# A change to a kernel

A Trainium2 kernel in raw Bass. Each change is traced through the code before it is run; then its result is given, and at the end why.

## The inputs

From the reference program:

~~~python
D_MODEL = 1024
BATCH = 1
SEQ = 256
DEPTH = 2
GRID_W = 64
ROPE_THETA = 10000.0
EPS = 1e-6
Q_BLOCK = 128
MLA_HEADS = 8
MLA_Q_LORA = 256
MLA_KV_LORA = 128
MLA_NOPE = 64
MLA_ROPE = 32
MLA_V = 64
MLA_QK = MLA_NOPE + MLA_ROPE
GQA_HEADS = 8
GQA_KV_HEADS = 2
GQA_HEAD_DIM = 64
POOL_WINDOWS = (2, 4, 8, 16)
POOL_GROUPS = 4
POOL_GROUP = 128
POOL_WIDTH = POOL_GROUPS * POOL_GROUP
N_BRANCH = 3
MLA_OUT = MLA_HEADS * MLA_V
GQA_OUT = GQA_HEADS * GQA_HEAD_DIM
D_FF = 2816
CONV_W = 3
IN_SIZES = (MLA_Q_LORA, MLA_KV_LORA, MLA_ROPE,
            GQA_HEADS * GQA_HEAD_DIM, GQA_KV_HEADS * GQA_HEAD_DIM, GQA_KV_HEADS * GQA_HEAD_DIM,
            POOL_WIDTH, N_BRANCH * D_MODEL)
IN_WIDTH = (MLA_Q_LORA + MLA_KV_LORA + MLA_ROPE
            + (GQA_HEADS + 2 * GQA_KV_HEADS) * GQA_HEAD_DIM
            + POOL_WIDTH + N_BRANCH * D_MODEL)
PLE_DIM = 256
HEAD_DIM = 64
DIFF_HEADS = 4
DSA_HEADS = 8
IDX_HEADS = 8
IDX_DIM = 64
TOPK_MAX = 256
N_GROUPS = 4
D_EXPERT = 256
def setup_inputs(seed=0):
    out = dict(first_inputs(seed))
    for name, value in second_inputs(seed + 1).items():
        if name != "x":
            out[name + "_2"] = value
    return out
def setup_inputs(seed=0):
    import zlib
    import numpy as np
    out = dict(_drawn_inputs(seed))
    spreads = {}
    factors = {'mla_q_norm_g': 2.944,
     'mla_q_head_g': 2.921,
     'mla_k_head_g': 2.713,
     'gqa_q_head_g': 3.018,
     'gqa_k_head_g': 2.96,
     'ffn_conv_b': 2.801,
     'diff_subln_g_2': 8.0,
     'ln1_g_2': 2.866,
     'ln1_b_2': 2.937,
     'b_route_group_2': 8.0,
     'b_route_expert_2': 8.0,
     'ln2_g_2': 3.539,
     'ln2_b_2': 3.038}
    for name, (base, spread) in spreads.items():
        noise = np.random.default_rng([zlib.crc32(name.encode()), seed]).standard_normal(out[name].shape)
        drawn = base * np.exp(spread * noise) if base else spread * noise
        out[name] = __import__('jax').numpy.asarray(drawn.astype(out[name].dtype))
    for name, factor in factors.items():
        out[name] = (out[name] * factor).astype(out[name].dtype)
    return out
~~~

## The kernel

This version passes the check below. Parts that the changes do not touch are left out, as marked.

~~~python
from contextlib import ExitStack
import numpy as np
import concourse.bass as bass
from concourse import mybir
F32 = mybir.dt.float32
F32R = mybir.dt.float32r
I32 = mybir.dt.int32
ACT = mybir.ActivationFunctionType
ALU = mybir.AluOpType
AX_X = mybir.AxisListType.X
P = 128
S = 256
T = S // P
D = 1024
KD = D // P
# ... lines 16 to 20 left out
GQA_H, GQA_KV, HD = 8, 2, 64
# ... lines 22 to 31 left out
DIFF_H, DSA_H, IDX_H = 4, 8, 8
# ... lines 33 to 41 left out
C_GA = C_IW + IDX_H
C_ATT = C_GA
RING = 3
CHUNK = 2048
CAP = 32
BE = P // CAP
QE = 4
QB = QE // BE
NQ = N_E // QE
KX = 512 // (QE * CAP)
NX = KD // KX
# ... lines 53 to 57 left out
FFN_TURN = (6, 2, (1, 1, 2, 2, 0, 0))
# ... lines 59 to 74 left out
class LayerSignals:
    SHARED = ("dve_chain", "hi_ready", "lo_ready", "chunk_used")
# ... lines 77 to 85 left out
class Chain:
    def __init__(self, eng, done):
        self.eng, self.done, self.n, self.i, self.per = eng, done, 0, None, 0
    def __call__(self, ins):
        self.n += 1
        ins.then_inc(self.done, 1)
        self.eng.wait_ge(self.done, later(self.n, self.i, self.per))
# ... lines 93 to 98 left out
class Lots:
    def __init__(self, order, filled, drained, before=None):
        count = list(before.count) if before else [0] * len(filled)
        self.count = count
        self.filled_s, self.drained_s, self.use = filled, drained, {}
        for name, lot in order:
            self.use[name] = (lot, count[lot])
            count[lot] += 1
    def claim(self, pe, name, i=None, per=0):
        self.wait_before(pe, name, i, per)
        return self.use[name][0]
    def filled(self, name):
        return self.filled_s[self.use[name][0]]
    def drained(self, name):
        return self.drained_s[self.use[name][0]]
    def wait_filled(self, eng, name, i=None, per=0):
        lot, n = self.use[name]
        eng.wait_ge(self.filled_s[lot], later(n + 1, i, per))
        return lot
    def wait_before(self, eng, name, i=None, per=0):
        lot, n = self.use[name]
        if n:
            eng.wait_ge(self.drained_s[lot], later(n, i, per))
    def wait_drained(self, eng, name, i=None, per=0):
        lot, n = self.use[name]
        eng.wait_ge(self.drained_s[lot], later(n + 1, i, per))
class Stream:
    def __init__(self, K, L, names, widths, ends, loads, turn, free_after, wide_from=None, fourth=None,
                 by_pool=(), before=None):
        self.K, self.L, self.names, self.width, self.ends = K, L, names, widths, ends
# ... lines 129 to 132 left out
        self.landed, self.ready, self.used, self.before = {}, {}, {}, {}
        self.raw_slot, self.raw_free = {}, {}
        slot, ready, used = (list(before.slots), before.chunks, before.uses) if before else ([0] * (RING + 1), 0, 0)
        last = [None] * RING
        wide = self.at[wide_from] if wide_from else len(names)
        for j, n in enumerate(names):
# ... lines 139 to 144 left out
            ready += 1
            self.landed[n], self.ready[n], self.before[n] = slot[raw], ready, last[r]
            self.raw_slot[n] = raw
            self.raw_free[n] = (self.ready[last[r]] if last[r] else 0) if q < RING else ready - 4
# ... lines 149 to 152 left out
        self.slots, self.chunks, self.uses = slot, ready, used
        self.ring = RING if wide_from is None else RING + 1
        self.next_hi = self.next_lo = 0
        self.by_pool = by_pool
# ... lines 157 to 165 left out
    def wait_used(self, eng, name, i=None):
        if name in self.ends:
            lot = self.L.use[self.ends[name]][0]
# ... lines 169 to 174 left out
    def split_hi(self, act, name, i=None):
        K, r, n = self.K, self.slot(name), self.columns(name)
        act.wait_ge(self.arrived(name), later(self.landed[name], i, 16 * self.turn_chunks // self.ring))
        for other in self.free_after.get(name, [self.before[name]] if self.before[name] else []):
            if other in self.at:
                self.wait_used(act, other, i)
            else:
                self.L.wait_filled(act, other, i, self.turn_lots[self.L.use[other][0]])
        act.activation(K.hi[:, r, 0:n], self.raw(name)[:, 0:n], ACT.Copy).then_inc(K.sig["hi_ready"], 1)
    def split_lo(self, dve, name, i=None):
        K, r, n = self.K, self.slot(name), self.columns(name)
        dve.wait_ge(K.sig["hi_ready"], later(self.ready[name], i, self.turn_chunks))
        dve.tensor_tensor(K.lo[:, r, 0:n], self.raw(name)[:, 0:n], K.hi[:, r, 0:n].bitcast(F32),
                          ALU.subtract).then_inc(K.sig["lo_ready"], 1)
    def hi_to(self, act, name, n=0):
        while self.next_hi <= min(self.at[name] + n, len(self.names) - 1):
            if self.names[self.next_hi]:
                self.split_hi(act, self.names[self.next_hi])
            self.next_hi += 1
    def lo_to(self, dve, name, n=0):
        while self.next_lo <= min(self.at[name] + n, len(self.names) - 1):
            chunk = self.names[self.next_lo]
            if chunk and chunk not in self.by_pool:
                self.lo_in_order(dve, chunk, self.names[self.next_lo - 1] in self.by_pool)
            self.next_lo += 1
    def lo_by_pool(self, pool):
        for chunk in self.by_pool:
            self.lo_in_order(pool, chunk, self.names[self.at[chunk] - 1] not in self.by_pool)
    def lo_in_order(self, eng, chunk, after_other):
        if after_other and self.ready[chunk] > 1:
            eng.wait_ge(self.K.sig["lo_ready"], self.ready[chunk] - 1)
        self.split_lo(eng, chunk)
    def parts(self, pe, name, i=None):
        K, r = self.K, self.slot(name)
        pe.wait_ge(K.sig["lo_ready"], later(self.ready[name], i, self.turn_chunks))
        return K.hi[:, r, :], K.lo[:, r, :]
    def done(self, last, name):
        if name not in self.ends:
            last.then_inc(self.K.sig["chunk_used"], 1)
# ... lines 214 to 234 left out
        self.ps = [ctx.enter_context(nc.psum_tensor(f"lot{n}", [P, 2, 512], F32)) for n in range(4)]
    def signals(self, sig):
        self.sig = sig
        self.landed = [sig[f"landed{r}"] for r in range(RING + 1)]
        self.filled = [sig[f"filled{n}"] for n in range(6)]
# ... lines 240 to 242 left out
        K = Layer()
        K.nc, K.A, K.ps = self.nc, self.A, self.ps
        K.raw, K.hi, K.lo, K.x, K.ident, K.stat = self.raw, self.hi, self.lo, self.x, self.ident, self.stat
        K.landed, K.filled, K.drained = self.landed, self.filled, self.drained
        K.sig = LayerSignals(self.sig, n)
# ... lines 248 to 255 left out
def token_product(K, ST, pe, out, xT, name, start, stop, k0, kn, n, tiles=range(T), c0=0, cn=None, i=None):
    w = [v[:, 0:kn * n].rearrange("p (k c) -> p k c", k=kn) for v in ST.parts(pe, name, i)]
    cn = n if cn is None else cn
    for t in tiles:
        for k in range(kn):
            last = mm3(pe, out(t), [v[:, k0 + k, t * P:(t + 1) * P] for v in xT],
                       [v[:, k, c0:c0 + cn] for v in w], start and k == 0, stop and k == kn - 1)
    return last
def project(K, L, ST, pe, name, chunks, n, xT, kn=4, turned=()):
    lot = L.claim(pe, name)
    for c, chunk in enumerate(chunks):
        for half in turned[c:c + 1] if len(chunks) > 1 else turned:
            L.wait_drained(pe, half)
        last = token_product(K, ST, pe, lambda t: K.ps[lot][:, t, 0:n], xT, chunk, c == 0, c == len(chunks) - 1,
                             c * kn, kn, n)
        ST.done(last, chunk)
    last.then_inc(L.filled(name), 1)
def transpose_x(K, L, pe, src, names, normed=None):
# ... lines 274 to 276 left out
        lot = L.claim(pe, name)
# ... lines 278 to 285 left out
def act_hi(K, L, act, name, dst, src=None):
    lot = L.wait_filled(act, name)
    act.activation(dst, flat(K.ps[lot][:, :, :]) if src is None else src(lot), ACT.Copy)\
       .then_inc(K.sig[f"hi_{name}"], 1)
def dve_lo(K, L, dve, name, dst, hi, src=None):
    lot = L.use[name][0]
# ... lines 292 to 294 left out
class Attention:
    def __init__(self, K, L, tag, units, q, k, v, scale, p, pt, mask=None, out=None, norms=None):
        self.K, self.L, self.tag, self.units = K, L, tag, units
# ... lines 298 to 313 left out
        lot = self.L.claim(pe, f"{self.tag}S{u}")
# ... lines 315 to 322 left out
        K, L, tag = self.K, self.L, self.tag
# ... lines 324 to 351 left out
        K = self.K
# ... lines 353 to 388 left out
    def seen(self, *tiles):
        if self.mask is None:
            return [[a for a in tiles]]
        return [[a[:, :, t, 0:n] for a in tiles] for t, n in enumerate(self.keys)]
# ... lines 393 to 406 left out
    def exps(self, act, u, last_turned=None):
        K, L, tag = self.K, self.L, self.tag
# ... lines 409 to 413 left out
        lot = L.use[f"{tag}S{u}"][0]
# ... lines 415 to 424 left out
        K, L, tag = self.K, self.L, self.tag
# ... lines 426 to 444 left out
        K, L, tag = self.K, self.L, self.tag
        neg = K.stat[:, 208:216].rearrange("p (b n) -> p b n", b=2)
        top = K.stat[:, 216:220]
        lot = L.wait_filled(dve, f"{tag}S{u}")
# ... lines 449 to 474 left out
        K, L, tag = self.K, self.L, self.tag
# ... lines 476 to 524 left out
def ffn_load(K, ST, sp, steps, source):
    def load(name, i=None):
        ST.may_load(sp, name, i)
        e = true_step(int(name[1:]), i)
        sp.dma_start(ST.raw(name).rearrange("p (k c) -> p k c", k=T if name[0] == "D" else KD),
# ... lines 530 to 538 left out
def ffn_pe(K, L, ST, pe, steps, xT, h):
    def hidden(e, i=None):
        lot = L.claim(pe, f"H{e}", i, 1)
        for bank, name in enumerate((f"G{e}", f"U{e}")):
            w = [v[:, 0:CHUNK].rearrange("p (k c) -> p k c", k=KD) for v in ST.parts(pe, name, i)]
            for f in range(2):
                for k in range(KD):
                    last = mm3(pe, K.ps[lot][:, bank, f * S:(f + 1) * S], [v[:, k, f * P:(f + 1) * P] for v in w],
                               [v[:, k, :] for v in xT], k == 0, k == KD - 1)
            ST.done(last, name)
# ... lines 549 to 637 left out
        last = dve.bn_stats(stats[:, t, c, :], K.x[:, t, c * 512:(c + 1) * 512])
    link(last)
def moments(K, dve, link):
    stats = K.stat[:, 176:200].rearrange("p (t c n) -> p t c n", t=T, c=2)
    both = K.stat[:, 226:230].rearrange("p (t n) -> p t n", t=T)
    for t in range(T):
        last = dve.bn_aggr(both[:, t, :], stats[:, t, :, :])
    link(last)
    return both[:, :, 0:1], both[:, :, 1:2]
# ... lines 647 to 668 left out
def moments_of(K, dve, link, t):
    both = K.stat[:, 226:230].rearrange("p (t n) -> p t n", t=T)
    link(dve.bn_aggr(both[:, t, :], K.stat[:, 176:200].rearrange("p (t c n) -> p t c n", t=T, c=2)[:, t, :, :]))
    return both[:, t, 0:1], both[:, t, 1:2]
# ... lines 673 to 687 left out
def transpose_tile(K, L, pe, src, name, t, normed):
    lot = L.claim(pe, name)
    dst = flat(K.ps[lot][:, :, :])
    for k in range(KD):
        if k % 4 == 0 and normed is not None:
            pe.wait_ge(normed, 2 * t + k // 4 + 1)
        last = pe.transpose(dst[:, k * P:(k + 1) * P], src[:, t, k * P:(k + 1) * P], K.ident[:, :])
    last.then_inc(L.filled(name), 1)
def by_feature(K, lot):
    return flat(K.ps[lot][:, :, :]).rearrange("p (k s) -> p k s", k=KD)
# ... lines 698 to 715 left out
class OneTiles:
    def __init__(self, K):
        K.base = K.floor
# ... lines 719 to 725 left out
        self.hT_hi = tile("hT_hi", [P, KD, S], F32R)
        self.hT_lo = tile("hT_lo", [P, KD, S], F32R)
# ... lines 728 to 760 left out
def block_one(K, M, layer):
    nc, A, sig, st = K.nc, K.A, K.sig, K.stat
# ... lines 763 to 773 left out
    L = Lots(order, K.filled, K.drained)
    ST = Stream(K, L, names, ONE_WIDTHS, ONE_ENDS | ffn_ends(FF_STEPS), {}, FFN_TURN, {},
                by_pool=())
    K.h = M.conv[:, 1, :, :]
    hT = (M.hT_hi, M.hT_lo)
# ... lines 779 to 827 left out
    with nc.Block() as block:
# ... lines 829 to 852 left out
        def _(pe):
            transpose_x(K, L, pe, M.tmp, ("xT0", "xT1"), sig["n1_normed"])
            project(K, L, ST, pe, "lat", ("lat0", "lat1"), LATENT, hT, turned=("xT0", "xT1"))
            project(K, L, ST, pe, "gkv", ("gkv",), 2 * GQA_KV * HD, hT, kn=KD)
            gq = L.claim(pe, "gq")
            last = token_product(K, ST, pe, lambda t: K.ps[gq][:, t, :], hT, "gq0", True, False, 0, 4, 512)
            ST.done(last, "gq0")
# ... lines 860 to 866 left out
            token_product(K, ST, pe, lambda t: K.ps[gq][:, t, :], hT, "gq1", False, True, 4, 4, 512)\
# ... lines 868 to 870 left out
            for name, chunk, n, k0, kn in (("q", "uq", MLA_H * MLA_QK, 0, 2), ("kv", "ukv", MLA_H * 2 * HD, 2, 1)):
                for t in range(T):
                    lot = L.claim(pe, f"{name}{t}")
                    for bank in range(2):
                        c0, cn = bank * 512, min(512, n - bank * 512)
                        last = token_product(K, ST, pe, lambda t: K.ps[lot][:, bank, 0:cn], cT, chunk, True, True,
                                             k0, kn, n, tiles=(t,), c0=c0, cn=cn)
                    last.then_inc(L.filled(f"{name}{t}"), 1)
            project(K, L, ST, pe, "pool", ("pool0", "pool1"), 512, hT)
# ... lines 880 to 884 left out
            project(K, L, ST, pe, "g4", ("g4a", "g4b"), 512, hT)
# ... lines 886 to 894 left out
            project(K, L, ST, pe, "g5", ("g5a", "g5b"), 512, hT)
# ... lines 896 to 903 left out
            project(K, L, ST, pe, "g2", ("g2a", "g2b"), 512, hT)
# ... lines 905 to 920 left out
            def gate_half(g, t, c):
                if c == 0:
                    L.claim(pe, f"g{g}t{t}")
                chunk = f"g{g}{'ab'[c]}"
                last = token_product(K, ST, pe, lambda t: K.ps[3][:, 1, :], hT, chunk, c == 0, c == 1,
                                     4 * c, 4, 512, tiles=(t,))
                if c == 1:
                    last.then_inc(L.filled(f"g{g}t{t}"), 1)
                elif t == 1:
                    ST.done(last, chunk)
            def branch_tile(name, t, xT):
                L.claim(pe, f"{name}t{t}")
                token_product(K, ST, pe, lambda t: K.ps[3][:, 1, :], xT, name, True, True, 0, 4, 512, tiles=(t,))\
# ... lines 934 to 937 left out
            project(K, L, ST, pe, "g3", ("g3a", "g3b"), 512, hT)
# ... lines 939 to 994 left out
            def branch_m(c, t):
                if t == 0:
                    L.claim(pe, f"bm{c}")
                token_product(K, ST, pe, lambda t: K.ps[c][:, t, :], (M.mT_hi, M.mT_lo), f"bm{c}", True, True, 0, 4, 512,
                              tiles=(t,)).then_inc(L.filled(f"bm{c}") if t else sig["bm_first"], 1)
# ... lines 1000 to 1008 left out
            def out_part(c, k, t):
                return token_product(K, ST, pe, lambda t: K.ps[(3, 0)[t]][:, c, :], hT, f"wo{c}{k}", k == 0, k == 1,
                                     4 * k, 4, 512, tiles=(t,))
# ... lines 1012 to 1021 left out
            ST.done(out_part(0, 0, 1), "wo00")
# ... lines 1023 to 1027 left out
            ST.done(out_part(1, 0, 1), "wo10")
            ST.done(out_part(0, 1, 1), "wo01")
# ... lines 1030 to 1034 left out
            ffn_pe(K, L, ST, pe, FF_STEPS, hT, (M.h_hi, M.h_lo))
        @block.scalar
        def _(act):
# ... lines 1038 to 1124 left out
            for u, after in enumerate(("bg1", "bm0", "bm1", None)):
# ... lines 1126 to 1129 left out
                if after:
                    ST.hi_to(act, after)
# ... lines 1132 to 1159 left out
            def last_step():
                e = FF_STEPS - 1
                lot = L.use[f"H{e}"][0]
# ... lines 1163 to 1179 left out
        def _(dve):
# ... lines 1181 to 1275 left out
            lot = L.use["py"][0]
# ... lines 1277 to 1377 left out
            def add_halves(t):
                lot = L.use[f"wot{t}"][0]
# ... lines 1380 to 1405 left out
            def outer_taps(e, i):
                lot = L.use[f"H{e}"][0]
# ... lines 1408 to 1422 left out
            def add(e, i, t):
                return dve.tensor_tensor(K.x[:, t, :], K.x[:, t, :],
                                         flat(K.ps[L.use[f"Y{e}t{t}"][0]][:, :, :]), ALU.add)
            def last_step():
                e = FF_STEPS - 1
                lot = L.use[f"H{e}"][0]
# ... lines 1429 to 1443 left out
                L.wait_drained(dve, f"H{e}")
                dve.wait_ge(sig["silu"], e + 1)
                dve.tensor_tensor(K.h, M.conv[:, 0, :, :], K.h, ALU.mult).then_inc(sig["h_full"], 1)
            ffn_dve(K, L, ST, dve, FF_STEPS, outer_taps, product, add, (M.h_hi, M.h_lo),
                    lambda i: link.enter(i, 2), link.leave, last_step)
# ... lines 1449 to 1455 stand in the diff
TWO_WIDTHS = {"ik": KD * (HD + IDX_H)}
TWO_ENDS = {"ik": "ik", "wo11": "wot1", "wple": "pl1",
            "bd0": "bd0t1", "bd1": "bd1", "bs0": "bs0", "bs1": "bs1"}
TWO_ENDS |= {f"{n}1": n for n in ("iq", "dq", "dk", "sq", "sk", "dv", "sv")}
TWO_ENDS |= {f"g{g}b": f"g{g}t1" for g in range(4)}
TWO_COLUMNS = {"dq": C_DQ, "dk": C_DK, "dv": C_DV, "sq": C_SQ, "sk": C_SK, "sv": C_SV, "iq": C_IQ}
class TwoTiles:
    def __init__(self, K):
        K.base = K.floor
# ... lines 1465 to 1473 left out
        self.hT_hi = tile("hT_hi", [P, KD, S], F32R)
        self.hT_lo = tile("hT_lo", [P, KD, S], F32R)
# ... lines 1476 to 1496 left out
        self.nT = over("nT", [P, KD, S], "hT_hi")
        self.y_hi = over("y_hi", [P, QB, D], "iqT", F32R)
        self.y_lo = over("y_lo", [P, QB, D], "hT_lo", F32R)
        self.xw = over("xw", [P, KD, QE * CAP], "hT_lo", off=4 * KB)
        self.xg = over("xg", [P, T, KD, P], "tmp")
# ... lines 1502 to 1516 left out
        self.w_route = tile("w_route", [P, KD, N_ROUTE])
# ... lines 1518 to 1539 left out
    nc, A, sig, st = K.nc, K.A, K.sig, K.stat
# ... lines 1541 to 1578 left out
class DiffAttention(Attention):
    def pe_turn(self, pe, u):
        K, L = self.K, self.L
        p = self.p[:, u % 2, 0:T * S].rearrange("p (t k) -> p t k", t=T)
        d = K.ps[L.use[f"{self.tag}T{u}"][0]][:, 0, :].rearrange("p (c q) -> p c q", c=T)
# ... lines 1584 to 1588 left out
        K = self.K
# ... lines 1590 to 1673 left out
class Experts:
    def __init__(self, K, M, source):
        assert QB == 1
        self.K, self.M, self.source = K, M, source
        sig = K.sig
        order = expert_lots()
        self.L = Lots(order, [sig[f"e_filled{n}"] for n in range(E_LOTS)], [sig[f"e_drained{n}"] for n in range(E_LOTS)])
# ... lines 1681 to 1693 left out
        self.parts = {"G": KD, "U": KD, "D": T, "p": 4}
# ... lines 1695 to 1706 left out
    def filled(self, eng, name, i=None):
        lot = self.L.use[name][0]
        self.L.wait_filled(eng, name, i, self.per[lot])
        return lot
    def drained(self, eng, name, i=None):
        self.L.wait_drained(eng, name, i, self.per[self.L.use[name][0]])
    def claim(self, pe, name, i=None):
        return self.L.claim(pe, name, i, self.per[self.L.use[name][0]])
# ... lines 1715 to 1738 left out
    def load_more(self, sp, name, i):
        if name in self.ends:
            lot, n = self.L.use[self.ends[name]]
# ... lines 1742 to 1754 left out
    def done(self, last, name):
        if name in self.ends:
            last.then_inc(self.L.filled(self.ends[name]), 1)
        else:
            last.then_inc(self.K.sig["e_used"], 1)
    def gather(self, pe, q, i=None):
        K, M = self.K, self.M
# ... lines 1762 to 1774 left out
        K, M = self.K, self.M
# ... lines 1776 to 1782 left out
    def hidden(self, pe, q, s, half, i=None):
        K, M = self.K, self.M
        name = f"H{q}.{s}"
        lot = self.L.use[name][0]
# ... lines 1787 to 1790 left out
        chunks = up_chunks(q, s)[half * BE:(half + 1) * BE]
        w = [self.weights(pe, chunk, i) for chunk in chunks]
        for k in range(KD):
            for j, chunk in enumerate(chunks):
                rows = slice((s * BE + j) * CAP, (s * BE + j + 1) * CAP)
                last = pe.matmul(K.ps[0][j * CAP:(j + 1) * CAP, lot, half * D_E:(half + 1) * D_E], M.xw[:, k, rows],
                                 w[j][:, k, :], start=k == 0, stop=k == KD - 1)
                if k == KD - 1:
                    self.done(last, chunk)
    def turn(self, pe, q, s, i=None):
        K, M = self.K, self.M
# ... lines 1802 to 1806 left out
    def down(self, pe, q, s, i=None, halves=(0, 1)):
        K, M = self.K, self.M
# ... lines 1809 to 1813 left out
        chunks = down_chunks(q, s)
        w = [self.weights(pe, chunk, i) for chunk in chunks]
        for n in halves:
            for f in range(2):
                for j, chunk in enumerate(chunks):
                    last = pe.matmul(K.ps[2][j * CAP:(j + 1) * CAP, n, :], M.h[:, f, j * CAP:(j + 1) * CAP],
                                     w[j][:, f, n * 512:(n + 1) * 512], start=f == 0, stop=f == 1)
                    if n == f == 1:
# ... lines 1822 to 1831 stand in the diff
        self.drained(pe, f"W{q}")
        if n == 0:
            pe.wait_ge(self.K.sig["e_half_lo"], 1)
        else:
            self.drained(pe, f"Y{q}.0")
# ... lines 1837 to 1839 left out
        K, M = self.K, self.M
        lot = self.claim(pe, name, i)
# ... lines 1842 to 1845 left out
    def second_gate(self, pe, c, t):
        K, M = self.K, self.M
        name = f"P{c}.{t}"
        lot = self.claim(pe, name)
        for k in range(KD):
            chunk = f"pg{c}{k // 4}"
            w = self.weights(pe, chunk)
            last = pe.matmul(K.ps[1][:, lot - 2, :], M.nT[:, k, t * P:(t + 1) * P], w[:, k % 4, :], start=k == 0,
                             stop=k == KD - 1)
            if t == T - 1 and k == 3:
                self.done(last, chunk)
        last.then_inc(self.L.filled(name), 1)
    def second_sigmoid(self, act, c, t):
        lot = self.filled(act, f"P{c}.{t}")
# ... lines 1860 to 1879 left out
    def deal_features(self, act, t):
        act.wait_ge(self.K.sig["n1_normed"], 2 * (t + 1))
        act.activation(self.M.xg[:, t, :, :], self.K.x[:, t, :].rearrange("p (c k) -> p k c", k=KD), ACT.Copy)\
# ... lines 1883 to 1888 left out
    def silu(self, act, q, s, i=None):
        lot = self.filled(act, f"H{q}.{s}", i)
        if i is None and (q or s):
            before = (q, s - 1) if s else (q - 1, QB - 1)
            self.drained(act, f"H{before[0]}.{before[1]}")
# ... lines 1894 to 1921 left out
        lot = self.filled(dve, name)
# ... lines 1923 to 1930 left out
        M, sig = self.M, self.K.sig
# ... lines 1932 to 1945 left out
        M, sig = self.M, self.K.sig
# ... lines 1947 to 1960 left out
    def product(self, dve, q, s, i=None):
# ... lines 1962 to 1964 left out
        if i is None and (q or s):
            before = (q, s - 1) if s else (q - 1, QB - 1)
            self.filled(dve, f"T{before[0]}.{before[1]}")
        b = q * QB + s
        lot = self.L.use[f"H{q}.{s}"][0]
# ... lines 1970 to 1986 left out
    def overflow(self, eng):
        eng.wait_ge(self.K.sig["overflow"], 1)
        return eng.value_load(self.M.over[0:1, 0:1], min_val=0, max_val=1)
def norm_dve_of(K, dve, link, tag, t, g, b, between=None):
# ... lines 1991 to 1996 left out
        last = dve.scalar_tensor_tensor(x, x, mean, g[:, h * 512:(h + 1) * 512], ALU.subtract, ALU.mult)
# ... lines 1998 to 2006 left out
def block_two(K, M, layer, before=None, out=None):
    nc, A, sig, st = K.nc, K.A, K.sig, K.stat
    order = [("xTt0", 0), ("xTt1", 1), ("iq", 2), ("ik", 3), ("dq", 0), ("dk", 1), ("sq", 2), ("iqT", 3), ("ikT", 0),
             ("sk", 1), ("I0", 2), ("I1", 3), ("I2", 2), ("I3", 3), ("dv", 0), ("dqT", 3), ("dkT", 2),
             ("sv", 1), ("skT", 3), ("sqT", 2)]
    order += Attention.lots("da", DIFF_H, then="sa", out=4) + Attention.lots("sa", DSA_H // 2, begun=True, out=4)
    order += [(f"g{g}t{t}", 5) for g in range(4) for t in range(T)] + [("bd0t0", 5), ("bd0t1", 5)]
# ... lines 2014 to 2025 stand in the diff
    over_two = lambda m: m[:, :, :].unsqueeze(1).to_broadcast([P, 2, T, S])
    da = DiffAttention(K, L, "da", DIFF_H, q=pair(M.dqT), k=pair(M.dkT),
                       v=lambda u, h, c: M.pr[:, c, C_DV + u * P:C_DV + (u + 1) * P],
                       scale=HD ** -0.5, p=M.p, pt=M.pt, mask=over_two(M.causal), out=M.ya)
    sa = Attention(K, L, "sa", DSA_H // 2, q=pair(M.sqT), k=pair(M.skT),
                   v=lambda u, h, c: M.pr[:, c, C_SV + (2 * u + h) * HD:C_SV + (2 * u + h + 1) * HD],
                   scale=HD ** -0.5, p=M.p, pt=M.pt, mask=over_two(M.bias), out=(M.sT_hi, M.sT_lo))
    def source(name):
# ... lines 2034 to 2036 left out
        if name == "ik":
# ... lines 2038 to 2057 left out
    E = Experts(K, M, expert_source)
    stage.E, stage.sig = E, sig
    def sync(sp):
        for name in TWO_CHUNKS:
            ST.may_load(sp, name)
            if before and name in first_slot:
                before.E.wait_free(sp, E_RAW[first_slot[name]])
# ... lines 2065 to 2071 stand in the diff
                                 (M.route_b[:, 0:N_G], A["b_route_group_2"][layer]),
                                 (M.route_b[:, N_G:N_ROUTE], A["b_route_expert_2"][layer])):
                    sp.dma_start(dst, src.partition_broadcast(P)).then_inc(sig["rows"], 16)
                for c0, c1, w in ((0, N_G, "w_route_group_2"), (N_G, N_ROUTE, "w_route_expert_2")):
                    sp.dma_start(M.w_route[:, :, c0:c1], A[w][layer].rearrange("(k p) c -> p k c", p=P))\
# ... lines 2077 to 2081 left out
            if before and name == "bd0":
# ... lines 2083 to 2103 left out
        for j, chunk in ((8, "wo01"), (0, "wo11")):
            sp.wait_ge(sig["lo_ready"], ST.ready[chunk])
# ... lines 2106 to 2109 left out
        sp.wait_ge(sig["lo_ready"], ST.ready["wple"])
        E.load(sp, E.names[10], E.expert(E.names[10]))
        for j, chunk in ((15, "wo11"), (13, "wple")):
            ST.wait_used(sp, chunk)
# ... lines 2114 to 2121 left out
        more = E.overflow(sp)
# ... lines 2123 to 2134 left out
    def tensor(pe):
        def both(*names):
            for n in names:
                L.wait_drained(pe, n)
        def group(name):
            project(K, L, ST, pe, name, (f"{name}0", f"{name}1"), 512, hT)
        def turn(name, src, pairs):
            lot = L.claim(pe, name)
            d = flat(K.ps[lot][:, :, :]).rearrange("p (k s) -> p k s", k=4)
            for k in range(pairs):
# ... lines 2145 to 2171 stand in the diff
        pe.wait_ge(sig["index_ready"], 1)
        turn("iqT", M.pr[:, :, C_IQ:C_IK], 4)
        turn("ikT", M.ik2[:, :, :], 1)
        group("sk")
        both("iqT", "ikT")
# ... lines 2177 to 2193 left out
        both("dqT", "dkT", "dv")
        def gate_half(g, t, c):
            if c == 0:
                L.claim(pe, f"g{g}t{t}")
            chunk = f"g{g}{'ab'[c]}"
            last = token_product(K, ST, pe, lambda t: K.ps[3][:, 1, :], hT, chunk, c == 0, c == 1,
                                 4 * c, 4, 512, tiles=(t,))
            if c == 1:
                last.then_inc(L.filled(f"g{g}t{t}"), 1)
            elif t == 1:
                ST.done(last, chunk)
        def branch_first(t):
            L.claim(pe, f"bd0t{t}")
            token_product(K, ST, pe, lambda t: K.ps[3][:, 1, :], (M.yT_hi, M.yT_lo), "bd0", True, True, 0, 4, 512,
                          tiles=(t,)).then_inc(L.filled(f"bd0t{t}"), 1)
        da.scores(pe, 0)
        da.scores(pe, 1)
        both("skT")
# ... lines 2212 to 2214 left out
        both("sqT", "sv")
# ... lines 2216 to 2250 left out
        both("yT")
# ... lines 2252 to 2255 left out
        lot = L.claim(pe, "bd1")
        token_product(K, ST, pe, lambda t: K.ps[2][:, t, :], (M.yT_hi, M.yT_lo), "bd1", True, True, 0, 4, 512)\
            .then_inc(L.filled("bd1"), 1)
        def branch_s(c, t):
            lot = L.use[f"bs{c}"][0]
            if t == 0:
                L.claim(pe, f"bs{c}")
            token_product(K, ST, pe, lambda t: K.ps[lot][:, t, :], (M.sT_hi, M.sT_lo), f"bs{c}", True, True, 0, 4, 512,
                          tiles=(t,)).then_inc(L.filled(f"bs{c}") if t else sig["bs_first"], 1)
# ... lines 2265 to 2273 left out
        def out_part(c, k, t):
            return token_product(K, ST, pe, lambda t: K.ps[(2, 1)[t]][:, c, :], hT, f"wo{c}{k}", k == 0, k == 1,
                                 4 * k, 4, 512, tiles=(t,))
        both("saO3")
# ... lines 2278 to 2280 left out
        both("bd0t1")
        turn_merged(0)
        if before:
# ... lines 2284 to 2287 left out
        both("mT0")
        out_part(0, 0, 0)
        ST.done(out_part(0, 0, 1), "wo00")
# ... lines 2291 to 2294 left out
        both("mT1")
        out_part(0, 1, 0)
        out_part(1, 1, 0).then_inc(L.filled("wot0"), 1)
        ST.done(out_part(1, 0, 1), "wo10")
        ST.done(out_part(0, 1, 1), "wo01")
        transpose_tile(K, L, pe, K.x, "nTt0", 0, sig["n1_normed"])
        out_part(1, 1, 1).then_inc(L.filled("wot1"), 1)
        def second_products(c):
            lot = L.claim(pe, f"pl{c}")
            token_product(K, ST, pe, lambda t: K.ps[lot][:, t, :], (M.pT_hi, M.pT_lo), "wple", True, True,
                          0, 2, D, c0=c * 512, cn=512).then_inc(L.filled(f"pl{c}"), 1)
        def route_tile(t):
            lot = L.use["rt"][0]
# ... lines 2308 to 2312 left out
            both(f"nTt{t}")
            for k in range(KD):
                last = pe.matmul(K.ps[lot][:, t, 0:N_ROUTE], M.nT[:, k, t * P:(t + 1) * P], M.w_route[:, k, :],
                                 start=k == 0, stop=k == KD - 1)
# ... lines 2317 to 2319 left out
        both("pT")
# ... lines 2321 to 2327 left out
        out = K.ps[L.use["rank"][0]]
# ... lines 2329 to 2332 left out
        both("rt")
        E.gather(pe, 0)
        both("rank")
        L.claim(pe, "count")
        out = K.ps[L.use["count"][0]]
        pe.matmul(out[:, 1, 0:N_E], ones, M.r32_r[:, 0, :], start=True, stop=False)
        pe.matmul(out[:, 1, 0:N_E], ones, M.r32_r[:, 1, :], start=False, stop=True).then_inc(L.filled("count"), 1)
        both("pl0")
# ... lines 2341 to 2344 left out
            E.gather(pe, 1)
        both("count")
        for q in range(NQ - 1):
            E.hidden(pe, q + 1, 0, 0)
            E.turn(pe, q, 0)
# ... lines 2350 to 2355 stand in the diff
                E.gather(pe, q + 2)
            E.turn_rows(pe, q + 1)
            for c in range(2):
                if PLE_AT.get(c) == q:
                    E.second_gate(pe, c, 0)
                    E.second_gate(pe, c, 1)
            if q == 0:
# ... lines 2363 to 2371 stand in the diff
        E.give_half(pe, NQ - 1, 1)
        with pe.If(more_rounds > 0):
            with pe.Fori(0, (S // CAP - 1) * NQ) as i:
                E.gather(pe, NQ, i)
                E.turn_rows(pe, NQ, i)
# ... lines 2377 to 2381 left out
                E.give(pe, NQ, i)
    def first_hi(act, name):
        if before:
            for slot in E_SPLIT[first_slot[name]]:
                before.E.wait_free(act, slot)
        ST.hi_to(act, name)
    def tile_hi(act, t):
        act_hi(K, L, act, f"xTt{t}", M.hT_hi[:, :, t * P:(t + 1) * P], lambda lot: by_feature(K, lot))
    def tile_lo(dve, t):
        dve_lo(K, L, dve, f"xTt{t}", M.hT_lo[:, :, t * P:(t + 1) * P], M.hT_hi[:, :, t * P:(t + 1) * P],
               lambda lot: by_feature(K, lot))
    def scalar(act):
# ... lines 2394 to 2397 left out
        def whole(ps):
            return ps[:, :, :]
        def columns(name):
            ST.hi_to(act, f"{name}1", 2)
            c = TWO_COLUMNS[name]
            take(name, M.pr[:, :, c:c + 512], whole)
# ... lines 2404 to 2413 stand in the diff
        act.activation(st[:, 122:124], st[:, 122:124], ACT.Exp).then_inc(sig["lam_exps"], 1)
        columns("dq")
        columns("dk")
        columns("sq")
        take("iqT", flat(M.iqT[:, :, :]))
# ... lines 2419 to 2476 left out
        if before:
# ... lines 2478 to 2493 left out
        def half_turned(t):
            lot = L.wait_filled(act, f"nTt{t}")
            n = (KD, 4)[t]
# ... lines 2497 to 2508 left out
        take("pl1", M.pl[:, 1, :, :], whole)
        E.act_pieces(act, 0)
        E.silu(act, 0, 0)
        if QB == 1:
            E.act_pieces(act, 1)
# ... lines 2514 to 2519 stand in the diff
                E.act_pieces(act, q + 2)
            for c in range(2):
                if PLE_AT.get(c) == q:
                    E.second_sigmoid(act, c, 0)
# ... lines 2524 to 2530 stand in the diff
        with act.If(more_rounds > 0):
            with act.Fori(0, (S // CAP - 1) * NQ) as i:
                E.act_pieces(act, NQ, i)
                for s in range(QB):
                    E.silu(act, NQ, s, i)
# ... lines 2536 to 2546 stand in the diff
        def tt(out, a, b, op):
            return dve.tensor_tensor(out, a, b, op)
        def take(name, dst, part=None):
            lot = L.wait_filled(dve, name)
            dve.tensor_copy(dst, flat(K.ps[lot][:, :, :]) if part is None else part(K.ps[lot]))\
               .then_inc(L.drained(name), 1)
        cos, sin = M.rot[:, :, 0:8], M.rot[:, :, 8:16]
        if before is None:
# ... lines 2555 to 2564 stand in the diff
        lam = M.lam[:, 0:4 * HD].rearrange("p (a b d) -> p a b d", a=2, b=2)
        prod = M.scratch[:, 0:2 * HD].rearrange("p (a d) -> p a d", a=2)
        link(tt(prod, lam[:, :, 0, :], lam[:, :, 1, :], ALU.mult))
        dve.tensor_reduce(st[:, 122:124], prod, AX_X, ALU.add).then_inc(sig["lam_dots"], 1)
        L.wait_drained(dve, "iq")
        L.wait_drained(dve, "ik")
# ... lines 2571 to 2573 left out
        dve.tensor_scalar(M.wi[:, :, :], M.pr[:, :, C_IW:C_GA], IDX_H ** -0.5, None, ALU.mult)\
           .then_inc(sig["index_ready"], 1)
        ST.lo_to(dve, "dq1", 1)
# ... lines 2577 to 2580 left out
        ST.lo_to(dve, "dk1", 2)
# ... lines 2582 to 2586 left out
        ST.lo_to(dve, "sq1", 2)
        take("ikT", M.ikT[:, :], lambda ps: ps[:, 0, 0:S])
        ST.lo_to(dve, "sk1", 2)
# ... lines 2590 to 2626 left out
        rounds(0, 7, {1: ("sv1", 0), 3: ("g0a", 0), 5: ("g0b", 0)})
# ... lines 2628 to 2674 left out
        if before:
# ... lines 2676 to 2689 left out
        lot = L.wait_filled(dve, "bd1")
# ... lines 2691 to 2693 left out
        def merge_s(c, t):
            lot = L.use[f"bs{c}"][0]
# ... lines 2696 to 2721 left out
        lot = L.wait_filled(dve, "wot0")
# ... lines 2723 to 2728 left out
        lot = L.use["wot1"][0]
# ... lines 2730 to 2738 left out
        lot = L.wait_filled(dve, "nTt1")
        dve.tensor_copy(M.nT[:, 4:8, P:S], by_feature(K, lot)[:, 4:8, :]).then_inc(L.drained("nTt1"), 1)
        lot = L.wait_filled(dve, "rt")
# ... lines 2742 to 2780 left out
        lot = L.wait_filled(dve, "rank")
# ... lines 2782 to 2795 left out
        lot = L.wait_filled(dve, "count")
# ... lines 2797 to 2800 left out
        dve.tensor_copy(M.over[:, 0:1], st[:, 164:165]).then_inc(sig["overflow"], 1)
# ... lines 2802 to 2805 left out
        for q in range(NQ - 1):
            if q < NQ - 2:
                E.rows(dve, q + 2)
            if q:
                E.adds(dve, q - 1)
                E.back(dve, q)
# ... lines 2812 to 2817 stand in the diff
                E.weigh_rows(dve, q + 2)
            E.product(dve, q + 1, 0)
            if q < NQ - 2:
                E.out_lo(dve, q, 0)
            for c in range(2):
# ... lines 2823 to 2829 stand in the diff
        E.half_lo(dve, NQ - 1, 0)
        E.add_half(dve, NQ - 1, 0, 0)
        E.add_half(dve, NQ - 1, 1, 0)
        stats_of(K, dve, 0, 0)
        link(stats_of(K, dve, 1, 0))
# ... lines 2835 to 2838 left out
        with dve.If(more_rounds > 0):
# ... lines 2840 to 2848 left out
                E.adds(dve, NQ, i)
            E.added(dve, NQ, (S // CAP - 1) * NQ - 1)
            for t in range(T):
                stats_of(K, dve, t, 0)
                last = stats_of(K, dve, t, 1)
# ... lines 2854 to 2859 stand in the diff
        ST.lo_by_pool(pool)
# ... lines 2861 to 2867 stand in the diff
    return stage
INS = ["x", "attn_norm_g", "w_in", "mla_q_norm_g", "mla_w_uq", "mla_kv_norm_g", "mla_w_ukv", "mla_q_head_g",
       "mla_k_head_g", "gqa_q_head_g", "gqa_k_head_g", "pool_w", "pool_scale", "w_branch_mla", "w_branch_gqa",
       "w_branch_pool", "w_out", "ffn_norm_g", "ffn_w_up", "ffn_conv_w", "ffn_conv_b", "ffn_w_down", "p_2",
       "positions_2", "w_in_2", "diff_lambda_2", "diff_subln_g_2", "w_branch_diff_2", "w_branch_dsa_2", "w_out_2",
# ... lines 2873 to 2902 left out
def build(nc, A, out):
    with ExitStack() as ctx:
        K = Core(nc, ctx, A)
# ... lines 2906 to 2926 left out
        layer0.after = layer1
# ... lines 2928 to 2960 left out
~~~

## The check

Each version is built for the chip and then run in the instruction-level simulator with its race detector on. The run must end, and the outputs must be finite and agree with the reference within bounds. A version can fail by a data race, a semaphore race, a deadlock, NaN or inf, wrong values, a read of memory that it has not written, or a refusal by the build. The simulator fills memory that was never written with NaN and refuses most reads of bytes that still belong to an earlier tile.

## Change 1, to the kernel above

~~~diff
--- before.py
+++ after.py
@@ -1449,7 +1449,7 @@
         @block.gpsimd
         def _(pool):
             ST.lo_by_pool(pool)
-TWO_CHUNKS = ["iq0", "iq1", "ik", "dq0", "dq1", "dk0", "dk1", "sq0", "sq1", "sk0", "sk1", "dv0", "dv1", "sv0", "sv1",
+TWO_CHUNKS = ["ik", "iq0", "iq1", "dq0", "dq1", "dk0", "dk1", "sq0", "sq1", "sk0", "sk1", "dv0", "dv1", "sv0", "sv1",
               "g0a", "g0b", "g1a", "g1b", "g2a", "g2b", "g3a", "g3b", "bd0", "bd1", "bs0", "bs1",
               "wo00", "wo10", "wo01", "wo11", "wple"]
 N_ROUTE = N_G + N_E
@@ -1822,10 +1822,10 @@
                         self.done(last, chunk)
         if halves == (0,):
             last.then_inc(K.sig["e_half"], 1)
-    def give(self, pe, q, i=None):
+    def give(self, pe, q, i=None, tiles=range(T)):
         self.drained(pe, f"W{q}", i)
         self.drained(pe, f"Y{q}.0", i)
-        for t in range(T):
+        for t in tiles:
             for n in range(2):
                 self.give_part(pe, f"B{q}.{2 * t + n}", t, n, i)
     def give_half(self, pe, q, n):
@@ -2014,12 +2014,12 @@
     order += [("yT", 0), ("bs0", 1), ("bs1", 0), ("bd1", 2), ("mT0", 3), ("wot0", 2), ("wot1", 1), ("mT1", 0),
               ("pT", 3), ("nTt0", 0), ("pl0", 3), ("pl1", 2), ("nTt1", 0), ("rt", 1), ("rank", 0), ("count", 0)]
     L = Lots(order, K.filled, K.drained, before and before.L)
-    ST = Stream(K, L, TWO_CHUNKS, TWO_WIDTHS, TWO_ENDS, {}, FFN_TURN, {}, by_pool=("iq0",) if before else (),
+    ST = Stream(K, L, TWO_CHUNKS, TWO_WIDTHS, TWO_ENDS, {}, FFN_TURN, {}, by_pool=(),
                 before=before and before.ST)
     stage = Layer()
     stage.L, stage.ST, stage.after = L, ST, None
     x_normed = before and before.sig["n2_normed"]
-    first_slot = {"iq0": 0, "iq1": 1, "ik": 2}
+    first_slot = {"ik": 0, "iq0": 1, "iq1": 2}
     hT = (M.hT_hi, M.hT_lo)
     merged = M.tmp
     pair = lambda tile: lambda u, h: tile[h * HD:(h + 1) * HD, u, :]
@@ -2065,7 +2065,7 @@
             dst = ST.raw(name)[:, 0:ST.columns(name)]
             src = source(name)
             sp.dma_start(dst.rearrange("p (k c) -> p k c", k=src.shape[1]), src).then_inc(ST.arrived(name), 16)
-            if name == "ik":
+            if name == "iq1":
                 for dst, src in ((M.lam[:, 0:4 * HD], A["diff_lambda_2"][layer].rearrange("a d -> (a d)")),
                                  (M.lam[:, 4 * HD:4 * HD + 2], A["c_lam_init"][layer]),
                                  (M.sub[:, :], A["diff_subln_g_2"][layer]),
@@ -2145,27 +2145,27 @@
                 for t in range(T):
                     last = pe.transpose(d[:, k, t * P:(t + 1) * P], src[:, t, k * P:(k + 1) * P], K.ident[:, :])
             last.then_inc(L.filled(name), 1)
-        for t in range(T):
-            transpose_tile(K, L, pe, K.x, f"xTt{t}", t, x_normed)
-        def first_part(c, t):
-            lot = L.use["iq"][0]
-            both(f"xTt{t}")
-            last = token_product(K, ST, pe, lambda t: K.ps[lot][:, t, 0:512], hT, f"iq{c}", c == 0, c == 1, 4 * c, 4, 512,
-                                 tiles=(t,))
+        def first_part(name, t, c=0, chunks=1):
+            lot, n = L.use[name][0], 512 if chunks > 1 else HD + IDX_H
+            chunk = f"{name}{c}" if chunks > 1 else name
+            last = token_product(K, ST, pe, lambda t: K.ps[lot][:, t, 0:n], hT, chunk, c == 0, c == chunks - 1,
+                                 4 * c, KD // chunks, n, tiles=(t,))
             if t == 1:
-                ST.done(last, f"iq{c}")
-                if c == 1:
-                    last.then_inc(L.filled("iq"), 1)
+                ST.done(last, chunk)
+                if c == chunks - 1:
+                    last.then_inc(L.filled(name), 1)
+        transpose_tile(K, L, pe, K.x, "xTt0", 0, x_normed)
+        L.claim(pe, "ik")
         L.claim(pe, "iq")
-        first_part(0, 0)
-        if before:
-            first_part(1, 0)
-            first_part(0, 1)
-        else:
-            first_part(0, 1)
-            first_part(1, 0)
-        first_part(1, 1)
-        project(K, L, ST, pe, "ik", ("ik",), HD + IDX_H, hT, kn=KD)
+        both("xTt0")
+        first_part("ik", 0)
+        transpose_tile(K, L, pe, K.x, "xTt1", 1, x_normed)
+        first_part("iq", 0, 0, 2)
+        both("xTt1")
+        first_part("ik", 1)
+        first_part("iq", 1, 0, 2)
+        first_part("iq", 0, 1, 2)
+        first_part("iq", 1, 1, 2)
         group("dq")
         group("dk")
         group("sq")
@@ -2350,6 +2350,7 @@
             if q:
                 E.give(pe, q - 1)
             if q == NQ - 2:
+                more_rounds = E.overflow(pe)
                 E.down(pe, q, 0)
             E.hidden(pe, q + 1, 0, 1)
             if q < NQ - 2:
@@ -2363,9 +2364,9 @@
                 both("pl1")
             if q < NQ - 2:
                 E.down(pe, q, 0)
-        more_rounds = E.overflow(pe)
-        E.give(pe, NQ - 2)
+        E.give(pe, NQ - 2, tiles=(0,))
         E.turn(pe, NQ - 1, 0)
+        E.give(pe, NQ - 2, tiles=(1,))
         E.down(pe, NQ - 1, 0, halves=(0,))
         E.give_half(pe, NQ - 1, 0)
         E.down(pe, NQ - 1, 0, halves=(1,))
@@ -2404,10 +2405,10 @@
         if before is None:
             tile_hi(act, 0)
             tile_hi(act, 1)
-            ST.hi_to(act, "iq0", 1)
+            ST.hi_to(act, "iq0")
         else:
             tile_hi(act, 1)
-        first_hi(act, "ik")
+        first_hi(act, "iq1")
         columns("iq")
         ST.hi_to(act, "ik", 2)
         act.wait_ge(sig["lam_dots"], 1)
@@ -2514,6 +2515,7 @@
         for q in range(NQ - 1):
             E.turned(act, q, 0)
             if q == NQ - 2:
+                more_rounds = E.overflow(act)
                 E.out_hi(act, q, 0)
             E.silu(act, q + 1, 0)
             if q < NQ - 2:
@@ -2524,7 +2526,6 @@
                     E.second_sigmoid(act, c, 1)
             if q < NQ - 2:
                 E.out_hi(act, q, 0)
-        more_rounds = E.overflow(act)
         E.turned(act, NQ - 1, 0)
         E.half_hi(act, NQ - 1, 0)
         E.half_hi(act, NQ - 1, 1)
@@ -2536,11 +2537,11 @@
                     E.turned(act, NQ, s, i)
                     E.out_hi(act, NQ, s, i)
         if stage.after:
-            stage.after.first_hi(act, "iq0")
+            stage.after.first_hi(act, "ik")
         act.activation(st[:, 232:233], K.ident[:, 0:1], ACT.Sqrt)
         root_act_of(K, act, "n2", 0)
         if stage.after:
-            stage.after.first_hi(act, "iq1")
+            stage.after.first_hi(act, "iq0")
             stage.after.tile_hi(act, 0)
         root_act_of(K, act, "n2", 1)
     def vector(dve, link):
@@ -2555,10 +2556,9 @@
             tile_lo(dve, 0)
             tile_lo(dve, 1)
         else:
-            ST.lo_to(dve, "iq1")
+            ST.lo_to(dve, "iq0")
             tile_lo(dve, 1)
-        ST.lo_to(dve, "iq0", 2)
-        ST.lo_to(dve, "iq1", 2)
+        ST.lo_to(dve, "iq1", 1)
         ST.lo_to(dve, "ik", 2)
         take("ik", M.pr[:, :, C_IK:C_GA], lambda ps: ps[:, :, 0:HD + IDX_H])
         dve.wait_ge(sig["rows"], 80)
@@ -2812,6 +2812,7 @@
             if q < NQ - 2:
                 E.dve_pieces(dve, q + 2)
             else:
+                more_rounds = E.overflow(dve)
                 E.out_lo(dve, q, 0)
             E.row_weights(dve, q + 1)
             if q < NQ - 2:
@@ -2823,7 +2824,6 @@
                 if PLE_AT.get(c) == q:
                     E.added(dve, q - 1)
                     E.second_add(dve, link, c)
-        more_rounds = E.overflow(dve)
         E.adds(dve, NQ - 2)
         E.back(dve, NQ - 1)
         E.added(dve, NQ - 2)
@@ -2854,6 +2854,8 @@
             last.then_inc(sig["over_stats"], 1)
             dve.wait_ge(sig["over_stats"], 1)
         norm_dve_of(K, dve, link, "n2", 0, M.ln_g, M.ln_b)
+        if stage.after:
+            stage.after.ST.lo_to(dve, "ik")
         link(stats_of(K, dve, 1, 1))
         norm_dve_of(K, dve, link, "n2", 1, M.ln_g, M.ln_b, stage.after and (lambda dve: stage.after.tile_lo(dve, 0)))
     def gpsimd(pool):
@@ -2861,7 +2863,7 @@
         if before:
             L.wait_filled(pool, "iq")
             L.wait_drained(pool, "xTt1")
-            pool.wait_ge(sig["hi_ready"], ST.ready["ik"])
+            pool.wait_ge(sig["hi_ready"], ST.ready["iq1"])
             pool.sem_clear(K.sig.experts()).then_inc(sig["e_clear"], 1)
     stage.first_hi, stage.tile_hi, stage.tile_lo = first_hi, tile_hi, tile_lo
     stage.sync, stage.tensor, stage.scalar, stage.vector, stage.gpsimd = sync, tensor, scalar, vector, gpsimd
~~~

### Trace

1. The hunks in diff order.
- `TWO_CHUNKS`: `ik` moves to the front, so ring slots become ik=0, iq0=1, iq1=2. From index 3 (dq0) on, nothing moves.
- `give`: gains `tiles`; lots `B{q}.*`.
- Stream: `by_pool=()` always. `first_slot` is remapped to match.
- Sync: the `rows` loads are keyed on `iq1`, still the third chunk.
- PE front: `first_part` is general. Order is now xTt0, ik tile 0, xTt1, iq0 tile 0, ik tile 1, then the rest of iq. Lots 0, 1, 2, 3.
- PE, ACT and DVE: `E.overflow` moves inside the q loop at `q == NQ - 2`.
- PE tail: `give(NQ - 2)` is split around `turn(NQ - 1, 0)`.
- ACT front: `hi_to(act, "iq0")`, then `first_hi(act, "iq1")`. The previous stage's tail splits `ik`, then `iq0`.
- DVE front: the first stage runs `tile_lo` 0 and 1, then `lo_to("iq1", 1)`. A following stage runs `lo_to("iq0")`, then `tile_lo(1)`. The earlier stage's tail gains `stage.after.ST.lo_to(dve, "ik")`.
- Pool: waits `hi_ready` for `iq1` before the clear.

2. Ring arithmetic. Do the later slots or counts shift? dq0 has index 3, slot 0, and its predecessor is now `ik`. dq1 has slot 1 with predecessor iq0; dk0 has slot 2 with predecessor iq1. `ik` and `iq1` are in `TWO_ENDS`, so their use is read from the filled semaphore of their lots (3 and 2). iq0 uses `chunk_used`, and it is still the first chunk to do so. The PE increments for iq0 precede those of dq0. Every chunk from index 3 keeps its slot, so the loads at the tail keyed on wo01, wo11 and wple keep theirs. This closes.

3. `rows` loads. `if name == "iq1"` fires after the third load, the same position as before, and `dve.wait_ge(sig["rows"], 80)` has no changed count. This closes on the loop order of `TWO_CHUNKS`.

4. ACT and DVE lookahead. `columns("iq")` calls `hi_to("iq1", 2)`, now up to index 4, so dq0 and dq1. dq0 waits for lot 3 filled with `ik`; dq1 waits for iq0 used. Both come from PE work that needs only the first three chunks. On DVE, `lo_to("iq1", 1)` reaches index 3, dq0, whose `hi_ready` comes from that ACT split. `lo_to("ik", 2)` becomes empty (up to index 2), as does ACT's `hi_to("ik", 2)`. dq1 gets its low part in `lo_to("dq1", 1)`, after `wait_drained(dve, "iq")`; ACT drains iq before it waits for `lam_dots`. No cycle arises there.

5. Following stage (`before` set). Can PE pass `first_part("ik", 0)`? It calls `ST.parts(pe, "ik")`, a wait on `lo_ready` for ik. The previous stage's DVE runs `stage.after.ST.lo_to(dve, "ik")` between its two norms. That waits for `hi_ready`, given by `stage.after.first_hi(act, "ik")`, which ACT issues before `root_act_of(K, act, "n2", 0)`. `both("xTt0")` is met by the `tile_lo(dve, 0)` handed to the second norm. xTt1 then waits for the second norm, which stands behind ik's splits but needs nothing from PE's product of ik. This path runs through.

6. First stage (`before is None`). Does the same order hold there? PE now runs:
- `transpose_tile(K, L, pe, K.x, "xTt0", 0, x_normed)`, with `x_normed` None, so no wait on it;
- `both("xTt0")`;
- `first_part("ik", 0)`, which calls `token_product`, then `ST.parts`, so `pe.wait_ge(K.sig["lo_ready"], ...)` with `ready["ik"]` = 1 (`ready` starts at 0 without `before`);
- only after that, `transpose_tile(K, L, pe, K.x, "xTt1", 1, x_normed)`.

7. Who gives `lo_ready` its first increment in that stage? Pool: `lo_by_pool` loops over an empty `by_pool`, so never. DVE: the branch is `tile_lo(dve, 0)`, `tile_lo(dve, 1)`, and only afterwards `ST.lo_to(dve, "iq1", 1)`. `tile_lo(dve, 1)` is `dve_lo` on xTt1, whose input is the high part `hT_hi[:, :, 128:256]`. That is written by ACT's `tile_hi(act, 1)`, and `act_hi` begins with `L.wait_filled(act, "xTt1")`.

8. Could ACT help by another path? ACT in this branch runs `tile_hi(act, 0)`, `tile_hi(act, 1)`, `ST.hi_to(act, "iq0")`. The high split of ik itself is behind `tile_hi(act, 1)`. Lot 1 is filled with xTt1 only by `last.then_inc(L.filled(name), 1)` in the second `transpose_tile`. So even `hi_ready` for ik stays at 0, and `split_lo`, which waits for it, cannot run on any engine.

9. The cycle is: PE waits for `lo_ready >= 1` before it issues xTt1; DVE's low split of ik waits for ACT's high split of ik; ACT waits for xTt1 filled; PE has not issued xTt1. The sequencers take their streams in order. TensorE's reorder window, by the Trainium skill's TensorE page, only pulls weight loads ahead of matmuls, and MATMULs stay in program order, so xTt1's transposes cannot overtake. The old order issued both transposes before any `first_part`, which is why this branch could run.

10. Is that branch built? `build` keeps `layer0.after = layer1`, two chained stages, and `before is None` selects explicit code. The call lines are left out, but a chain needs a head and `layer0` is it. A leftover `lo_ready` count from block one would make the first waits wrong in the passing code too, since counts restart at 0 in `Stream`.

11. Remaining places. `E.overflow` waits for `overflow >= 1`, and DVE increments it at `M.over` before the q loop, so the earlier reads are ordered. In the split `give`, `turn(NQ - 1, 0)` takes its input from `E.product(dve, q + 1, 0)` at q = NQ - 2, issued before `adds(NQ - 2)`. Whether T shares a lot with B is in the left-out `expert_lots`. The Pool clear waits for `hi_ready` of iq1, the last of the three chunks whose splits wait on expert semaphores, which closes it.

12. Weighing. The cycle in step 9 lies at the start of the first block-two stage, holds on every schedule, and precedes the expert tail. The `T`/`B` lot question is only possible and comes later. The forecast is a deadlock with PE on `lo_ready`, ACT on xTt1 filled and DVE on the high part of xTt1.

Verdict before the run: it deadlocks (chance of passing: 4 in 100).

### Result

The version deadlocked.

~~~text
DeadlockException: Deadlock detected!
simulate(): machine quiescent with 52 timeline(s) still parked — deadlock:
  core 0 I-10439: parked on SemWait { wait: SyncWait { sync_type: semaphore, id: 156, ant_name: Some("hi_xTt1_0"), wait_mode: sem_ge_imm, wait_value: Some(1), wait_reg: None }, receive_overhead_ns: 7 }
  core 0 I-12171: parked on SemWait { wait: SyncWait { sync_type: semaphore, id: 177, ant_name: Some("filled2"), wait_mode: sem_ge_imm, wait_value: Some(18), wait_reg: None }, receive_overhead_ns: 8 }
  core 0 I-3705: parked on SemWait { wait: SyncWait { sync_type: semaphore, id: 232, ant_name: Some("lo_ready"), wait_mode: sem_ge_imm, wait_value: Some(1), wait_reg: None }, receive_overhead_ns: 0 }
[cut]
~~~

## Trying a fix

Steps 6 to 9 of the trace found this fault. PE's wait in `first_part("ik", 0)` is for `lo_ready` at 1, and the parked `hi_xTt1_0` at 1 is DVE's in `tile_lo(dve, 1)`. The wait on `filled2` at 18 is likely the following stage's Pool waiting for `iq`, a consequence.

~~~diff
--- before.py
+++ after.py
@@ -2156,9 +2156,12 @@
                     last.then_inc(L.filled(name), 1)
         transpose_tile(K, L, pe, K.x, "xTt0", 0, x_normed)
+        if before is None:
+            transpose_tile(K, L, pe, K.x, "xTt1", 1, x_normed)
         L.claim(pe, "ik")
         L.claim(pe, "iq")
         both("xTt0")
         first_part("ik", 0)
-        transpose_tile(K, L, pe, K.x, "xTt1", 1, x_normed)
+        if before:
+            transpose_tile(K, L, pe, K.x, "xTt1", 1, x_normed)
         first_part("iq", 0, 0, 2)
         both("xTt1")
~~~

In the first stage both transposes now precede every `first_part`, so ACT and DVE finish xTt1 and go on to split ik. Lot 1 is otherwise unused there, and each lot keeps its counts. The following stage keeps the interleaved order, whose splits of ik come from the earlier stage's tail. What remains is a fault hidden behind the deadlock, chiefly in the split `give`, since the lots of T and B are left out. That weighs little. Chance of passing: 87 in 100.

The patched version passed the check.

The pass confirms the PE-side cure; the version was not run on a chip. The patch cures the cycle and gives up, in the first stage only, ik's tile 0 product ahead of xTt1. Ordering the early splits before xTt1's halves on both ACT and DVE would be another place to mend. "Lot 1 is otherwise unused there" is false for the stage: `("dk", 1)` and `("sk", 1)` use it later; xTt1 is its first use.

## Why change 1 failed

The rule is that no wait in one in-order stream may depend on work that stands behind that wait in the same stream. It comes from the code's semaphore waits. The Trainium skill's hang page names unsatisfiable waits as a cause, and its TensorE page keeps MATMULs in program order, so a chip would hang too (not run). Before the change, both transposes stood ahead of every `first_part`, which protected the first stage.

The trace in hindsight. Steps 6 to 9 decided it and hold. Step 5's finding that the following stage runs through agrees with the patched version, which keeps that stage's order. Step 10 rested on left-out call lines; the result settles that the branch is built. Step 11 left the lots of T and B open in `expert_lots`; the patched version keeps the split `give`, and its pass shows no fault there in the simulator. The trace named no certain second fault, and the passing run shows none; the deadlocked run stopped too early to tell.

To carry over. When a product is moved ahead of a transpose on PE, follow the product's operand waits through every engine that serves them, in every branch, the first stage's included, and check that none of them stands behind that transpose.
